# A 32×32 block transpose on the vector engine, with a round trip through DRAM, added to the kernel's preamble

A Trainium2 kernel in Tile, reviewed for correctness before it was run.

## The reference

~~~python
import math
import jax, jax.numpy as jnp
from jax import lax
import numpy as np
D_MODEL = 1024
BATCH = 1
SEQ = 2048
DEPTH = 1
HEAD_DIM = 64
CONV_WIDTH = D_MODEL // 2
CONV_GROUPS = CONV_WIDTH // HEAD_DIM
CONV_K = 3
LRU_WIDTH = D_MODEL
LRU_HEADS = LRU_WIDTH // HEAD_DIM
LRU_CONV_K = 4
LRU_C = 8.0
MIX_WIDTH = CONV_WIDTH + LRU_WIDTH
IN_COLS = 3 * CONV_WIDTH + 2 * LRU_WIDTH
D_FF = 4 * D_MODEL
EPS = 1e-6
kernel_name = "hymba_style_shortconv_rglru_block"
def rmsnorm(x, g):
    xf = x.astype(jnp.float32)
    y = xf * lax.rsqrt(jnp.mean(xf * xf, axis=-1, keepdims=True) + EPS)
    return (y * g.astype(jnp.float32)).astype(x.dtype)
def causal_dwconv(x, w):
    k_len = w.shape[0]
    s = x.shape[1]
    xp = jnp.pad(x, ((0, 0), (k_len - 1, 0), (0, 0)))
    y = w[0] * xp[:, 0:s]
    for k in range(1, k_len):
        y = y + w[k] * xp[:, k:k + s]
    return y
def block_diag_linear(x, w, b):
    bt, s, _ = x.shape
    xh = x.reshape(bt, s, LRU_HEADS, HEAD_DIM)
    y = jnp.einsum('bshi,hij->bshj', xh, w).reshape(bt, s, LRU_WIDTH)
    return y + b
def rg_lru(x, w_a, b_a, w_x, b_x, lam):
    r = jax.nn.sigmoid(block_diag_linear(x, w_a, b_a).astype(jnp.float32))
    i = jax.nn.sigmoid(block_diag_linear(x, w_x, b_x).astype(jnp.float32))
    log_a = -LRU_C * r * jax.nn.softplus(-lam.astype(jnp.float32))
    a = jnp.exp(log_a)
    mult = jnp.sqrt(-jnp.expm1(2.0 * log_a))
    bx = mult * (i * x.astype(jnp.float32))
    def combine(lhs, rhs):
        a1, b1 = lhs
        a2, b2 = rhs
        return a1 * a2, a2 * b1 + b2
    _, h = lax.associative_scan(combine, (a, bx), axis=1)
    return h.astype(x.dtype)
def setup_inputs(seed: int = 0) -> dict:
    key = jax.random.key(seed)
    ks = jax.random.split(key, 20)
    L = DEPTH
    nrm = jax.random.normal
    x = nrm(ks[0], (BATCH, SEQ, D_MODEL), jnp.float32)
    norm_mix_g = 1.0 + 0.02 * nrm(ks[1], (L, D_MODEL), jnp.float32)
    w_in = nrm(ks[2], (L, D_MODEL, IN_COLS), jnp.float32) * D_MODEL ** -0.5
    conv_w = nrm(ks[3], (L, CONV_K, CONV_WIDTH), jnp.float32) * CONV_K ** -0.5
    rnn_conv_w = nrm(ks[4], (L, LRU_CONV_K, LRU_WIDTH), jnp.float32) * LRU_CONV_K ** -0.5
    rnn_conv_b = 0.01 * nrm(ks[5], (L, LRU_WIDTH), jnp.float32)
    w_a = nrm(ks[6], (L, LRU_HEADS, HEAD_DIM, HEAD_DIM), jnp.float32) * HEAD_DIM ** -0.5
    b_a = 0.01 * nrm(ks[7], (L, LRU_WIDTH), jnp.float32)
    w_x = nrm(ks[8], (L, LRU_HEADS, HEAD_DIM, HEAD_DIM), jnp.float32) * HEAD_DIM ** -0.5
    b_x = 0.01 * nrm(ks[9], (L, LRU_WIDTH), jnp.float32)
    a_c = jax.random.uniform(ks[10], (L, LRU_WIDTH), jnp.float32, 0.9, 0.999)
    s = a_c ** (1.0 / LRU_C)
    lru_lambda = jnp.log(s) - jnp.log1p(-s)
    g_norm_conv = 1.0 + 0.02 * nrm(ks[11], (L, CONV_WIDTH), jnp.float32)
    g_norm_rnn = 1.0 + 0.02 * nrm(ks[12], (L, LRU_WIDTH), jnp.float32)
    w_out = nrm(ks[13], (L, MIX_WIDTH, D_MODEL), jnp.float32) * MIX_WIDTH ** -0.5
    norm_mlp_g = 1.0 + 0.02 * nrm(ks[14], (L, D_MODEL), jnp.float32)
    w_mlp_in = nrm(ks[15], (L, D_MODEL, D_FF), jnp.float32) * D_MODEL ** -0.5
    w_mlp_out = nrm(ks[16], (L, D_FF, D_MODEL), jnp.float32) * D_FF ** -0.5
    final_norm_g = 1.0 + 0.02 * nrm(ks[17], (D_MODEL,), jnp.float32)
    return {"x": x, "norm_mix_g": norm_mix_g, "w_in": w_in, "conv_w": conv_w,
            "rnn_conv_w": rnn_conv_w, "rnn_conv_b": rnn_conv_b,
            "w_a": w_a, "b_a": b_a, "w_x": w_x, "b_x": b_x,
            "lru_lambda": lru_lambda, "g_norm_conv": g_norm_conv,
            "g_norm_rnn": g_norm_rnn, "w_out": w_out, "norm_mlp_g": norm_mlp_g,
            "w_mlp_in": w_mlp_in, "w_mlp_out": w_mlp_out,
            "final_norm_g": final_norm_g}
def reference(x, norm_mix_g, w_in, conv_w, rnn_conv_w, rnn_conv_b, w_a, b_a,
              w_x, b_x, lru_lambda, g_norm_conv, g_norm_rnn, w_out,
              norm_mlp_g, w_mlp_in, w_mlp_out, final_norm_g):
    split_pts = [CONV_WIDTH, 2 * CONV_WIDTH, 3 * CONV_WIDTH,
                 3 * CONV_WIDTH + LRU_WIDTH]
    for l in range(DEPTH):
        h = rmsnorm(x, norm_mix_g[l])
        u = jnp.einsum('bsd,dc->bsc', h, w_in[l])
        gate_b, gate_c, v, x_r, g = jnp.split(u, split_pts, axis=-1)
        y_conv = gate_b * causal_dwconv(gate_c * v, conv_w[l])
        xr = causal_dwconv(x_r, rnn_conv_w[l]) + rnn_conv_b[l]
        y_rnn = rg_lru(xr, w_a[l], b_a[l], w_x[l], b_x[l], lru_lambda[l])
        y_rnn = y_rnn * jax.nn.gelu(g)
        y = jnp.concatenate([rmsnorm(y_conv, g_norm_conv[l]),
                             rmsnorm(y_rnn, g_norm_rnn[l])], axis=-1)
        x = x + jnp.einsum('bsc,cd->bsd', y, w_out[l])
        h = rmsnorm(x, norm_mlp_g[l])
        z = jnp.square(jax.nn.relu(jnp.einsum('bsd,df->bsf', h, w_mlp_in[l])))
        x = x + jnp.einsum('bsf,fd->bsd', z, w_mlp_out[l])
    return rmsnorm(x, final_norm_g)
_drawn_inputs = setup_inputs
def setup_inputs(seed=0):
    import zlib
    import numpy as np
    out = dict(_drawn_inputs(seed))
    spreads = {}
    factors = {'b_a': 28.086,
     'b_x': 21.869,
     'g_norm_conv': 82.129,
     'g_norm_rnn': 62.939,
     'norm_mlp_g': 13.776,
     'final_norm_g': 23.358}
    for name, (base, spread) in spreads.items():
        noise = np.random.default_rng([zlib.crc32(name.encode()), seed]).standard_normal(out[name].shape)
        drawn = base * np.exp(spread * noise) if base else spread * noise
        out[name] = __import__('jax').numpy.asarray(drawn.astype(out[name].dtype))
    for name, factor in factors.items():
        out[name] = (out[name] * factor).astype(out[name].dtype)
    return out
~~~

## The kernel before

This version passed the check below.

Parts that the change does not touch are left out, as marked.

~~~python
from contextlib import ExitStack, nullcontext
from itertools import chain
import concourse.bass as bass
import concourse.tile as tile
from concourse import mybir
from concourse._compat import with_exitstack
from concourse.masks import make_identity
F32 = mybir.dt.float32
F32R = mybir.dt.float32r
AF = mybir.ActivationFunctionType
ALU = mybir.AluOpType
MUL, ADD, SUB, MAX = ALU.mult, ALU.add, ALU.subtract, ALU.max
P = 128
SEQ = 2048
D = 1024
KD = D // P
TB = 512
NB = SEQ // TB
NT = TB // P
NLRU = 8
NCONV = 4
COL_B, COL_C, COL_V, COL_X, COL_G = 0, 512, 1024, 1536, 2560
DFF = 4096
NS = DFF // 512
EPS = 1e-6
TSLOTS = 27
WSLOTS = 15
WARM = 6
AHEAD = 2
# ... lines 30 to 32 left out
IN_AHEAD = 3
SOONER = 200
PERIOD = 4
BG_FROM = 10
ORDER = (1, 2, 6, 5, 7, 3, 4)
GAP = 0.12
NEAR = 0.05
LOADED = 1.28
MOVED = 1.36
LANDED = 1.4
SWITCH = 6
SOON = 6
TAIL = 20
T_ROOM = 15
LEADS = (0, 0, 2, 3, 2, 1, 2, 2, 2, 2, 2, 3, 2, 2)
IN_W = ((1, 1), (2, 0), (2, 1), (3, 0), (3, 1))
D_SPLIT = 9
D_CONV = 18
D_SIG = 8
LEAVE_XR = 1
LEAVE_SUM = 2
NEED_W = 6
SUMS_FROM = 45.0
FACTORS = {}
for k in range(2):
    for n in range(4):
        FACTORS.setdefault(12 + 8 * n + 4 * k, []).append((True, 2 + k, n))
        FACTORS.setdefault(17 + 8 * n + 4 * k, []).append((False, 2 + k, n))
    for n in range(3):
        FACTORS.setdefault(46 + k + 2 * n, []).append((False, 2 + k, 4 + 2 * n))
PAIR_UNITS = "c0 g1 v0 x0 x1 x2 g0 x3 g2 b0 g3 c1 v1 b1".split()
PAIR_ITEMS = "c0.0 g1.0 bc1 hv00 hv0.0 G1.0 g1.1 G0.0 c0.1 x0.1 x1.1 v0.1 G0.1 x2.1 G1.1 x2.0 "
PAIR_ITEMS += "g0.1 x3.1 G2.0 x3.0 g2.1 g2.0 G2.1 b0.1 G3.0 b0.0 g3.1 G3.1 c1.0 g3.0 v1.0 b1.0 "
PAIR_ITEMS += "sB0 v1.1 qA0 c1.1 b1.1 sp0 W0 qA1 W1"
SUM_AT = ("x2 x2 b0 x3 g3", "x1 x1 x2 g2 c1", "x0 x1 x2 x3 g3")
def KEEP(u, n):
    return 3 <= u < n + 3
ROWS = [
    ("norm_mix_g", 8),
    ("conv_w", 12),
    ("rnn_conv_w", 32),
    ("rnn_conv_b", 8),
    ("b_a", 8),
    ("b_x", 8),
    ("b_x_swapped", 8),
    ("lru_lambda", 8),
    ("g_norm_conv", 4),
    ("g_norm_rnn", 8),
]
@with_exitstack
def block_kernel(
    ctx: ExitStack,
    tc: tile.TileContext,
    x,
    w_in,
    w_out,
    w_mlp_in,
    w_mlp_out,
    final_norm_g,
    x_t,
    rows_t,
    gate_w,
    mlp_g_t,
    out,
):
    nc = tc.nc
    V = nc.vector
    x = x[0]
    w_in = w_in[0]
    w_out = w_out[0]
    w1 = w_mlp_in[0]
    w2 = w_mlp_out[0]
    outf = out[0]
    cp = ctx.enter_context(tc.tile_pool(name="cp", bufs=1))
    cp.tile([P, 120], F32, name="pad")
    hp = ctx.enter_context(tc.tile_pool(name="hp", bufs=2))
    tp = ctx.enter_context(tc.tile_pool(name="tp", bufs=TSLOTS))
    wp = ctx.enter_context(tc.tile_pool(name="wp", bufs=WSLOTS))
    xp = ctx.enter_context(tc.tile_pool(name="xp", bufs=3))
    sp = ctx.enter_context(tc.tile_pool(name="sp", bufs=4))
    rp = ctx.enter_context(tc.tile_pool(name="rp", bufs=1))
    dp = ctx.enter_context(
        tc.tile_pool(name="dp", bufs=2, space=bass.MemoryType.DRAM)
    )
    psp = ctx.enter_context(
        tc.tile_pool(name="psp", bufs=4, space=bass.MemoryType.PSUM)
    )
    elsewhere = set()
    def temp(name, shape=(P, 2, TB), dt=F32):
        if name in elsewhere:
            return wp.tile(list(shape), dt, tag="w", name=name)
        return tp.tile(list(shape), dt, tag="t", name=name)
    def wtile(name, shape, dt=F32):
        return wp.tile(list(shape), dt, tag="w", name=name)
    def psum(name, shape=(P, 2, TB)):
        return psp.tile(list(shape), F32, tag="ps", name=name)
    def wide(name, extra):
        return xp.tile([P, 2, TB + extra], F32, tag="x", name=name)
    def small(name):
        return sp.tile([P, NT], F32, tag=name, name=name)
    def src_col(w, col):
        v = w[:, col : col + 256].rearrange("(k p) c -> p k c", p=P)
        return [v[:, 0:4, :], v[:, 4:8, :]], (P, 4, 256)
    units = []
    PAIRED = 2
    UNITS = ("x0", "g0", "x1")
    UNITS += tuple(PAIR_UNITS)
    SECOND = ("x1", "x3", "g1", "g3", "c1", "v1", "b1")
    COLS = dict(x=COL_X, g=COL_G, c=COL_C, v=COL_V, b=COL_B)
    for nm in UNITS:
        units.append((nm, src_col(w_in, COLS[nm[0]] + 256 * int(nm[1]))))
    raws = {}
    splits = {}
    NU = len(UNITS) - 3
    cache = {}
    def put_by(u, tiles):
        cache[units[u][0]] = []
        for part in tiles:
            row = []
            for k, t in enumerate(part):
                if k == 0 and units[u][0] in SECOND:
                    row.append(None)
                    continue
                d = dp.tile(list(t.shape), F32, name="d_w")
                nc.sync.dma_start(d, t.bitcast(F32))
                row.append(d)
            cache[units[u][0]].append(row)
    def is_kept(u):
        return units[u][0] in cache
    cursor = [0]
    def load_tiles(srcs, shape, name, new):
        tiles = []
        for s in srcs:
            r = new(name, shape)
            nc.sync.dma_start(r, s)
            tiles.append(r)
        return tiles
    def split_into(hi, lo, src, lo_engine=None):
        nc.scalar.copy(hi, src)
        return (lo_engine or V).tensor_tensor(lo, src, hi.bitcast(F32), SUB).ins
    def load_unit(u):
        if u >= len(units) or u in raws or u in splits:
            return
        if not is_kept(u):
            raws[u] = load_tiles(*units[u][1], "raw", wtile)
            return
        shape = units[u][1][1]
        his, los = [], []
        for hi_d, lo_d in zip(*cache[units[u][0]]):
            for to, d, nm in ((his, hi_d, "w_hi"), (los, lo_d, "w_lo")):
                t = wtile(nm, shape, F32R)
                made_at["sp"] = nc.sync.dma_start(t.bitcast(F32), d).ins
                to.append(t)
        splits[u] = (his, los)
    def split_unit(u, lo_engine=None):
        if u >= len(units) or u in splits:
            return
        load_unit(u)
        if u in splits:
            return
        shape = units[u][1][1]
        his, los = [], []
        for r in raws.pop(u):
            hi = wtile("w_hi", shape, F32R)
            lo = wtile("w_lo", shape, F32R)
            split_into(hi, lo, r, lo_engine)
            his.append(hi)
            los.append(lo)
        splits[u] = (his, los)
    def take(nm, ahead=AHEAD, lo_engine=None):
        u = cursor[0]
        assert units[u][0] == nm, (units[u][0], nm)
        cursor[0] += 1
        for v in range(u + 1, u + ahead + 1):
            load_unit(v)
        if ahead and not (u + ahead + 1 < len(units) and is_kept(u + ahead + 1)):
            load_unit(u + ahead + 1)
        for v in range(u + 1, u + ahead + 1):
            if v < len(units) and units[v][0] == "oB1":
                with tc.high_priority(SOONER):
                    split_unit(v, lo_engine)
            else:
                split_unit(v, lo_engine)
        if KEEP(u, NU):
            put_by(u, splits[u])
        return splits.pop(u)
    def passes(s, m):
        return [(s[0], m[0]), (s[0], m[1]), (s[1], m[0])]
    def mm_cols(ps, w, h, j, ks=range(KD)):
        for k in ks:
            pl = passes(w, h)
            for i, (ws, hs) in enumerate(pl):
                nc.tensor.matmul(
                    ps[:, j, :],
                    ws[k // 4][:, k % 4, j * P : (j + 1) * P],
                    hs(k),
                    start=k == 0 and i == 0,
                    stop=k == KD - 1 and i == len(pl) - 1,
                )
    def whole(h):
        return tuple((lambda k, t=t: t[:, k, :]) for t in h)
    made = {}
    ident = cp.tile([P, P], F32, name="ident")
    make_identity(nc, ident)
    ones_raw = temp("ones_raw", (P, P))
    nc.gpsimd.memset(ones_raw, 1.0)
    warm = cp.tile([P, 1], F32, name="warm")
    nc.scalar.activation(warm, ones_raw[:, 0:1], AF.Sqrt)
    ones_r = cp.tile([P, P], F32R, name="ones_r")
    nc.scalar.copy(ones_r, ones_raw)
    ones = ones_r.bitcast(F32)
    xt = {}
    xtt = {}
    def load_x(b, ths=(0, 1)):
        for th in ths:
            for dh in range(2):
                r = temp("x")
                r0 = b * TB + th * 256
                nc.sync.dma_start(
                    r,
                    x[r0 : r0 + 256, dh * 512 : dh * 512 + 512].rearrange(
                        "(t p) d -> p t d", p=P
                    ),
                )
                xt[b, th, dh] = r
    def load_xt(b, qs=range(4)):
        for q in qs:
            r = temp("xT")
            nc.sync.dma_start(
                r,
                x_t[q * 256 : q * 256 + 256, b * TB : b * TB + TB].rearrange(
                    "(k p) s -> p k s", p=P
                ),
            )
            xtt[b, q] = r
    def x_half(b, t, dh):
        return xt[b, t // 2, dh][:, t % 2, :]
    def gain(src):
        g = temp("gain", (P, D))
        nc.sync.dma_start(g, src[None, :].broadcast_to([P, D]))
        return g
    def load_gates():
        r = temp("gate_raw", (P, NLRU, P))
        nc.sync.dma_start(r, gate_w.rearrange("p (c q) -> p c q", q=P))
        return r
    gates = []
    def split_gates(r):
        hi = temp("gate_hi", (P, NLRU, P), F32R)
        lo = temp("gate_lo", (P, NLRU, P), F32R)
        split_into(hi, lo, r)
        gates[:] = hi, lo, 0
    gates_kept = []
    def keep_gates():
        for t in gates[:2]:
            d = dp.tile([P, NLRU, P], F32, name="d_gate")
            nc.sync.dma_start(d, t.bitcast(F32))
            gates_kept.append(d)
    def half_gates(k):
        n = NLRU // 2
        t = temp("gate_half", (P, 2, n, P), F32R)
        for i, d in enumerate(gates_kept):
            nc.sync.dma_start(t[:, i].bitcast(F32), d[:, n * k : n * k + n, :])
        gates[:] = t[:, 0], t[:, 1], n * k
    def start_w(u, i):
        srcs, shape = units[u][1]
        raws.setdefault(u, []).extend(load_tiles(srcs[i : i + 1], shape, "raw", wtile))
    nrows = sum(n for _, n in ROWS)
    prm = cp.tile([P, nrows], F32, name="prm")
    nc.sync.dma_start(prm, rows_t)
    for q in range(4):
        if q % 2 == 0:
            raws.setdefault(0, []).append(wtile("raw", units[0][1][1]))
        ks = slice(2 * (q % 2), 2 * (q % 2) + 2)
        (nc.sync if q else nc.scalar).dma_start(
            raws[0][q // 2][:, ks, :], units[0][1][0][q // 2][:, ks, :]
        )
        r = temp("xT")
        for i in range(2):
            k0 = 256 * q + 128 * i
            nc.sync.dma_start(r[:, i, :], x_t[k0 : k0 + P, 0:TB])
        xtt[0, q] = r
    start_w(1, 0)
    start_w(1, 1)
    load_x(0)
    off = {}
    o = 0
    for nm, n in ROWS:
        off[nm] = o
        o += n
    gmix = prm[:, off["norm_mix_g"] : off["norm_mix_g"] + KD]
    def rstd_of(dst, v, n):
        a = small("rs_a")[:, :n]
        s = small("rs_s")[:, :n]
        q = small("rs_q")[:, :n]
        V.tensor_scalar(a, v, 1.0 / D, EPS, MUL, ADD)
        root = nc.scalar.activation(s, a, AF.Sqrt)
        V.reciprocal(s, s)
        if n == 1:
            V.scalar_tensor_tensor(q, s, a, s, MUL, MUL)
        else:
            V.tensor_mul(q, s, s)
            V.tensor_mul(q, q, a)
        V.tensor_scalar(q, q, -0.5, 1.5, MUL, ADD)
        V.tensor_mul(dst, s, q)
        return root.ins
    HALF = [slice(0, 512), slice(512, D)]
    def squares(b, ts):
        s2 = [small("s2_%d" % i)[:, : len(ts)] for i in range(2)]
        for i in range(2):
            for k, t in enumerate(ts):
                xv = x_half(b, t, i)
                nc.scalar.activation(xv, xv, AF.Square, accum_out=s2[i][:, k : k + 1])
        return s2
    def norm_rows(s2, n):
        rs = small("rs_x")[:, :n]
        V.tensor_add(s2[0], s2[0], s2[1])
        rstd_of(rs, s2[0], n)
        return rs
    def diagonal(rs, n):
        hi = temp("diag_hi", (P, n, P), F32R)
        lo = temp("diag_lo", (P, n, P), F32R)
        for k in range(n):
            f = rs[:, k : k + 1]
            V.tensor_scalar(hi[:, k, :], ident, f, None, MUL)
            V.scalar_tensor_tensor(lo[:, k, :], ident, f, hi[:, k, :].bitcast(F32), MUL, SUB)
        return hi, lo
    def diagonal_act(rs, n):
        hi = temp("diag_hi", (P, n, P), F32R)
        lo = temp("diag_lo", (P, n, P), F32R)
        for k in range(n):
            f = rs[:, k : k + 1]
            nc.scalar.activation(hi[:, k, :], ident, AF.Copy, scale=f)
            V.scalar_tensor_tensor(lo[:, k, :], ident, f, hi[:, k, :].bitcast(F32), MUL, SUB)
        return hi, lo
    def spread(diag, n, ps=None):
        if ps is None:
            ps = psum("bc", (P, n * P))
        for i, d in enumerate(diag):
            nc.tensor.matmul(
                ps, ones_r, d.rearrange("p n q -> p (n q)"), start=i == 0, stop=i == 1
            )
        return ps
    def scale_rows(r, k0, ps, n):
        for k in range(n):
            V.scalar_tensor_tensor(r[:, k, :], r[:, k, :], gmix[:, k0 + k : k0 + k + 1], ps, MUL, MUL)
    def new_h():
        return (
            hp.tile([P, KD, TB], F32R, tag="h", name="h_hi"),
            hp.tile([P, KD, TB], F32R, tag="h", name="h_lo"),
        )
    start_x = psum("start_x")
    row0 = temp("row0")
    with tc.manual_schedule(
        engines={nc.scalar.engine, nc.vector.engine, nc.tensor.engine}
    ):
        h = new_h()
        for _ in range(WARM):
            nc.tensor.matmul(start_x[:, 0, :P], ones_raw, ones_raw, start=True, stop=True)
        for _ in range(WARM):
            nc.tensor.matmul(start_x[:, 0, :P], ones_raw, ones_raw, start=True, stop=True)
        his = [wtile("w_hi", units[0][1][1], F32R) for _ in range(2)]
        los = [wtile("w_lo", units[0][1][1], F32R) for _ in range(2)]
        w = (his, los)
        for q in range(4):
            n, ks = q // 2, slice(2 * (q % 2), 2 * (q % 2) + 2)
            if q == 0:
                V.tensor_copy(his[n][:, ks], raws[0][n][:, ks])
            for k in (2 * q, 2 * q + 1):
                nc.scalar.activation(
                    h[0][:, k], xtt[0, q][:, k % 2], AF.Copy, scale=gmix[:, k : k + 1]
                )
                if q and k % 2 == 0:
                    nc.scalar.copy(his[n][:, ks], raws[0][n][:, ks])
                V.scalar_tensor_tensor(
                    h[1][:, k],
                    xtt[0, q][:, k % 2],
                    gmix[:, k : k + 1],
                    h[0][:, k].bitcast(F32),
                    MUL,
                    SUB,
                )
                if k % 2 == 0:
                    V.tensor_tensor(
                        los[n][:, ks], raws[0][n][:, ks], his[n][:, ks].bitcast(F32), SUB
                    )
        for q in range(4):
            for n, (a, c) in enumerate(((0, 0), (0, 1), (1, 0))):
                for k in (2 * q, 2 * q + 1):
                    for j in range(2):
                        nc.tensor.matmul(
                            start_x[:, j],
                            w[a][k // 4][:, k % 4, j * P : (j + 1) * P],
                            h[c][:, k],
                            start=k == 0 and n == 0,
                            stop=k == KD - 1 and n == 2,
                        )
        raws.pop(0)
        cursor[0] = 1
        split_unit(1)
        w = take("g0", ahead=0)
        load_unit(2)
        s2 = squares(0, range(NT))
        split_unit(2)
        diag = diagonal(norm_rows(s2, NT), NT)
        start_g = psum("start_g")
        hk = whole(h)
        mm_cols(start_g, w, hk, 0, ks=range(4))
        mm_cols(start_g, w, hk, 1, ks=range(4))
        mm_cols(start_g, w, hk, 0, ks=range(4, KD))
        mm_cols(start_g, w, hk, 1, ks=range(4, KD))
        w = take("x1", ahead=0)
        start_x1 = psum("start_x1")
# ... lines 445 to 460 left out
    sp4 = cp.tile(L8, F32, name="sp4")
    sp8 = cp.tile(L8, F32, name="sp8")
    l_neg = cp.tile(L8, F32, name="l_neg")
    l_u = cp.tile(L8, F32, name="l_u")
    def softplus_begin():
        l_abs = cp.tile(L8, F32, name="l_abs")
# ... lines 467 to 469 left out
    def softplus_end():
        l_d, l_w, l_w2, l_s = (cp.tile(L8, F32, name="l_" + n) for n in ("d", "w", "w2", "s"))
# ... lines 472 to 484 left out
    halo = cp.tile([P, NLRU, 3], F32, name="halo")
    haloc = cp.tile([P, NCONV, 2], F32, name="haloc")
    state = cp.tile([P, NLRU, 1], F32, name="state")
# ... lines 488 to 509 left out
    def spill(nm, t):
        d = dp.tile(list(t.shape), F32, name="d_" + nm)
        made_at["sp"] = nc.sync.dma_start(d, t).ins
        return d
    def refill(nm, d):
        t = temp(nm, tuple(d.shape))
        made_at["sp"] = nc.sync.dma_start(t, d).ins
        return t
    def split_new(src, new, nm, lo_engine=None):
# ... lines 519 to 523 left out
    class Up:
# ... lines 525 to 529 left out
        def load(self, fs=range(2)):
# ... lines 531 to 533 left out
            for f in fs:
                pair = []
                for h in range(2):
                    r = wtile("w1", (P, 4, 256))
                    nc.sync.dma_start(r, v[f, h])
                    pair.append(r)
                if f == 0:
# ... lines 541 to 629 left out
    class Down:
# ... lines 631 to 636 left out
        def load(self, a, home=None):
# ... lines 638 to 642 left out
            for n, (nm, (f, e)) in enumerate(order):
                t = temp("w2") if home is None else home[:, n]
                nc.sync.dma_start(t, v[f, e])
                self.b[a, nm] = t
        def fetch(self, i, a, Z):
# ... lines 648 to 732 left out
    class Finish:
# ... lines 734 to 787 left out
        def send(self, t, half, queue=None):
            r0 = self.b * TB + t * P
            (queue or nc.sync).dma_start(outf[r0 : r0 + P, HALF[half]], x_half(self.b, t, half))
        def row_first(self, t, queue=None):
            xv = x_half(self.b, t, self.dh)
# ... lines 793 to 865 left out
    bcs = [cp.tile([P, TB], F32, name="bcs%d" % i) for i in range(2)]
    factors = {}
    nxt = {}
    def next_rows(b, n):
        r = temp("xq")
        r0, c0 = b * TB + n // 2 * 256, n % 2 * 512
        nc.sync.dma_start(
            r, x[r0 : r0 + 256, c0 : c0 + 512].rearrange("(t p) d -> p t d", p=P)
        )
# ... lines 875 to 957 left out
    def pair_mixers(h, end, st):
# ... lines 959 to 966 left out
        T_ADD, T_HALF, T_TAP, T_FIRST, T_SCAN = 1.14, 0.61, 0.665, 0.44, 1.19
        T_CAST, T_ACT, T_OUT, T_UNIT = 0.955, 0.61, 0.93, 5.45
        SIG, TANH, EXP, SQRT, GELU = ("s",), ("s", "e", "g"), ("e",), ("q",), ("g",)
# ... lines 970 to 1311 left out
        def out_weights(g):
            W = [P, 2, TB]
            due = [0.0]
            def fetched(at, *wanted):
# ... lines 1316 to 1319 left out
                for kh, dh in wanted:
# ... lines 1321 to 1323 left out
                    v = w_out[row : row + 256, :].rearrange("(j p) n -> p j n", p=P)
                    nc.sync.dma_start(t, v[:, :, 512 * dh : 512 * dh + 512])
                    tiles.append(t)
                return tiles
            def put(i, src):
# ... lines 1329 to 1334 left out
                for t in (hi.bitcast(F32), src):
                    d = dp.tile(W, F32, name="d_sum")
                    nc.sync.dma_start(d, t)
                    row.append(d)
                    flow.free("t", 1, flow.moved(1, flow.clock["V"]))
# ... lines 1340 to 1440 left out
    HALVES = {
# ... lines 1442 to 1444 left out
    PORDER = ("x0", "g0", "x1", "g1", "c", "v", "b")
    sums_of = {}
    in_mlp = []
    def prepare_sums():
        tt = V.tensor_tensor
        W = [P, 4, 256]
        def load(nm, f, k):
            t = xp.tile(W, F32, tag="x", name="w_in")
            unit = HALVES[nm][f]
            nc.sync.dma_start(t, src_col(w_in, COLS[unit[0]] + 256 * int(unit[1]))[0][k])
            return t
        def split(src):
# ... lines 1457 to 1459 left out
        def put(nm, i, hi, src):
            row = []
            for t in (hi.bitcast(F32), src):
                d = dp.tile(W, F32, name="d_sum")
                nc.sync.dma_start(d, t)
                row.append(d)
            sums_of[nm, i] = row
# ... lines 1467 to 1491 left out
    OUT_ROWS = (("oB0", "oB1", "oA0"), ("oB2", "oB3", "oA1"))
# ... lines 1493 to 1496 left out
    class In(Up):
        def load(self, i):
# ... lines 1499 to 1504 left out
            for d, nm in zip(ds, ("w_hi", "w_lo")):
                t = wtile(nm, (P, 4, 256), F32R)
                nc.sync.dma_start(t.bitcast(F32), d)
                row.append(t)
            self.ready[i] = tuple(row)
    LAST = (6, 7, 4, 5, 3)
    def mixers2(b, H, rest, st):
# ... lines 1512 to 1540 left out
        def spill_y(y):
            d = dp.tile(list(y.shape), F32, name="d_y")
# ... lines 1543 to 1769 left out
    H = {}
# ... lines 1771 to 1780 left out
    def first_operands():
        r = []
        for i in (1, 2):
            w = hp.tile([P, 2, 4, TB], F32R, tag="h", name="H%d" % i)
# ... lines 1785 to 1805 left out
    def rows(name, n):
        return rp.tile([P, n], F32, tag=name, name=name)
# ... lines 1808 to 1827 left out
    class WOut:
# ... lines 1829 to 1831 left out
        def load(self, i, g):
            row = []
            for n in range(2):
                t = wtile("w_o", (P, 2, TB), F32R)
                nc.sync.dma_start(t.bitcast(F32), out_sums[i, g][n])
                row.append(t)
            self.w[i, g] = row
# ... lines 1839 to 1861 left out
    def load_x_half(b, dh):
        for th in range(2):
            r = temp("x")
            r0 = b * TB + th * 256
            nc.sync.dma_start(
                r,
                x[r0 : r0 + 256, dh * 512 : dh * 512 + 512].rearrange("(t p) d -> p t d", p=P),
# ... lines 1869 to 1874 left out
    gm = cp.tile([P, KD], F32, name="gm")
    def pair_before_mlp(b, ups, by_hand):
# ... lines 1877 to 1925 left out
        B = (0, 1)
        Y = [None, None]
        s1 = {}
        def fetch(k, prs):
            for pr in prs:
                nc.sync.dma_start(y[k, pr // 2, pr % 2], st["yB"][k][pr])
        def homes():
            for k in range(2):
                raws_y = hp.tile([P, 4, 2, TB], F32, tag="h", name="y_raw")
# ... lines 1935 to 1967 left out
        X = []
# ... lines 1969 to 2042 left out
        TORDER = (0, 2, 1, 3)
# ... lines 2044 to 2060 left out
        Y = [psum("wo_w") for _ in range(2)]
# ... lines 2062 to 2155 left out
    def mlp(b, ups, r0, r1, t2, rest, xs, turns_at, prepared):
        Z = {}
# ... lines 2158 to 2162 left out
        for n in range(-LEAD1, len(seq)):
# ... lines 2164 to 2197 left out
            if s == NS - 1:
                if i in (1, 2):
# ... lines 2200 to 2202 left out
                    downs[0].load(i - 1, hp.tile([P, 4, 2, 512], F32, tag="h", name="w2_first"))
# ... lines 2204 to 2281 left out
    for b in range(0, NB, 2):
        ups = [Up(s, b < PAIRED or s == NS - 1) for s in range(NS)]
        with ExitStack() as stack:
            by_hand = lambda: stack.enter_context(
                tc.manual_schedule(
                    engines={nc.tensor.engine, nc.scalar.engine, nc.vector.engine}
                )
            )
# ... lines 2290 to 2293 left out
_INS = ["x", "w_in", "w_out", "w_mlp_in", "w_mlp_out", "final_norm_g",
        "x_t", "rows_t", "gate_w", "mlp_g_t"]
_OUTS = [((1, 2048, 1024), "float32")]
def kernel(**inputs):
# ... lines 2298 to 2321 left out
    for name in _INS:
# ... lines 2323 to 2325 left out
        args.append(nc.dram_tensor(f"in_{name}_dram", a.shape, _mybir.dt.from_np(a.dtype), kind="ExternalInput").ap())
    for i, (shape, dtype) in enumerate(_OUTS):
        dt = _mybir.dt.from_np(_np.dtype(dtype))
        args.append(nc.dram_tensor(f"out_{i}_dram", shape, dt, kind="ExternalOutput").ap())
# ... lines 2330 to 2334 left out
~~~

## The change

The added code tries a way of transposing on the chip. The vector engine transposes 32×32 blocks of a known all-ones tile into a strided staging tile, which is stored whole to a DRAM tile. Four loads, one per group of 32 partitions, then bring the blocks back with block row and block column exchanged, which would complete a full transpose. The results go to scratch tiles that nothing else reads, so the block's own computation is meant to stay as it was.

~~~diff
--- before.py
+++ after.py
@@ -240,8 +240,20 @@
     nc.scalar.activation(warm, ones_raw[:, 0:1], AF.Sqrt)
     ones_r = cp.tile([P, P], F32R, name="ones_r")
     nc.scalar.copy(ones_r, ones_raw)
     ones = ones_r.bitcast(F32)
+    tst = temp("tst", (P, P))
+    tsv = temp("tsv", (P, 2, 4, P))
+    nc.vector.transpose(tsv[:, 0, :, 0:32], ones_raw.rearrange("p (c j) -> p c j", j=32))
+    tsd = dp.tile([P, 2, 4, P], F32, name="tsd")
+    nc.vector.memset(tsv[:, 1], 0.0)
+    nc.sync.dma_start(tsd, tsv)
+    tsw = temp("tsw", (P, 2, 4, P))
+    for g in range(4):
+        nc.sync.dma_start(
+            tsw[32 * g : 32 * g + 32],
+            tsd.rearrange("(a i) k g j -> g i k a j", a=4)[g],
+        )
     xt = {}
     xtt = {}
     def load_x(b, ths=(0, 1)):
         for th in ths:
~~~

## The check

The check is the build for the chip, then a run in the instruction-level simulator with its race detector on. The run must end, and the outputs must be finite and agree with the reference within bounds. The ways it can end:

A. it passes
B. a data race: two accesses to the same memory (SBUF, PSUM or DRAM) that nothing orders, a PSUM bank conflict among them
C. a semaphore race: a wait that different increments can meet, or an increment or clear that is not ordered with a wait and can change what the wait sees
D. deadlock or hang: instructions wait on each other for ever, whether the build finds the cycle, the simulator stops, or the run times out
E. NaN or inf turns up in an output or on the way
F. wrong values: finite, but they differ from the reference by more than the check allows
G. a read of memory that was never written or still holds another tile's data, or an access out of bounds
H. the build refuses the kernel: no space, an operand or instruction that the hardware rules do not allow, or a check of the builder such as low-precision accumulation
I. the chip stops the program with an error

## The review, before the run

**Effect on the output.** `tsw`, `tsv` and `tsd` are used only in the new lines, and `tst` is never used. No existing operand changes, so wrong finite values are very unlikely. What can fail is the build of the new instructions, or a check on what they read.

**The reload DMA.** The source is `tsd.rearrange("(a i) k g j -> g i k a j", a=4)[g]`.
- `tsd` is `[128, 2, 4, 128]`, with word strides a=32768, i=1024, k=512, g=128, j=1.
- After `[g]` the source is i: 32×1024, k: 2×512, a: 4×32768, j: 128×1.
- The destination `tsw[32 * g : 32 * g + 32]` is 32 partitions of (2, 4, 128), so the shapes agree and nothing leaves the tensor.
- On the DRAM side i and k fold into 64×512. On the SBUF side i is the partition dim and cannot fold with k, while (k a j) is one run of 1024.
- If the builder wants one common shape for both sides, that shape has four dims: 32, 2, 4, 128.

Every other DMA whose pattern is visible needs at most three: `"(k p) c -> p k c"`, `"(t p) d -> p t d"`, `"(j p) n -> p j n"`. This is the only visible one whose two sides would need four dims in one common shape. No page at hand states a limit, but nothing visible in the passing version shows that four are accepted. The loop over `g` removes one dim out of five.

**The transpose operands.** The output `tsv[:, 0, :, 0:32]` is 128 × 4 × 32 with a step of 128 words, and the input is a 3-D view of `ones_raw`. The Trainium skill's VectorE page allows 32×32 blocks, and 128 partitions × 128 elements divide evenly. Whether the builder takes 3-D patterns here is a smaller unknown.

**Uninitialised bytes.** `tsv` holds 1024 words per partition.
- The transpose writes 4×32 = 128 of them.
- `nc.vector.memset(tsv[:, 1], 0.0)` writes 512 more.
- `tsv[:, 0, :, 32:128]`, which is 384 words, is never written.
- `nc.sync.dma_start(tsd, tsv)` reads all 1024.

The slot is fresh at this point because `ones_raw` is still live in another one, so those words are the simulator's NaN fill rather than an earlier tile's bytes. They travel to DRAM and on to `tsw`, and no engine computes on them. If the build goes through, a check on DMA reads or on non-finite data stops the run here; without such a check, the NaN is dead.

**Ordering.** `ones_raw` comes from the gpsimd memset, and the transpose depends on it. The store depends on the transpose and on the memset of `tsv`. The four loads depend on the store through the DRAM tile, the same store-then-load pattern as `put_by` and `load_unit`. The four writes to `tsw` cover disjoint partitions. Tile generates all the semaphores. Safe.

**Slots.** `(P, 2, 4, P)` fp32 is 4 KiB per partition, the same as `(P, 2, TB)`, so the tag does not grow. Early on, `ones_raw`, `tsv`, `tsw`, four `xT`, four `x` and `row0` make 12 of 27 slots. `tsv` and `tsw` are released after their last DMA. `tst` is never written, so it should take no slot; `pad` is a precedent for an unwritten tile. The store may hold up the first loads on the sync queue, which costs only time.

**PSUM and numerics.** PSUM is untouched, and no output depends on the new values.

**Least trusted place.** The four-dim reload is trusted least because the build meets it before any simulation. The partly written `tsv` comes next.

Chances: A 0.22, B 0.02, C 0.01, D 0.04, E 0.10, F 0.01, G 0.20, H 0.39, I 0.01.

Forecast: H

## The result

The version read memory that it had not written, or went out of bounds.

~~~text
RuntimeError: Attempt to read data for sbuf tensor tsv_94 (id: 10) accessed memory that's partially uninitialized
~~~

## The repair

A later version passed the same check. Against the failing version:

~~~diff
--- before.py
+++ after.py
@@ -240,18 +240,19 @@
     nc.scalar.activation(warm, ones_raw[:, 0:1], AF.Sqrt)
     ones_r = cp.tile([P, P], F32R, name="ones_r")
     nc.scalar.copy(ones_r, ones_raw)
     ones = ones_r.bitcast(F32)
     tst = temp("tst", (P, P))
     tsv = temp("tsv", (P, 2, 4, P))
     nc.vector.transpose(tsv[:, 0, :, 0:32], ones_raw.rearrange("p (c j) -> p c j", j=32))
     tsd = dp.tile([P, 2, 4, P], F32, name="tsd")
     nc.vector.memset(tsv[:, 1], 0.0)
+    nc.vector.memset(tsv[:, 0, :, 32:], 0.0)
     nc.sync.dma_start(tsd, tsv)
     tsw = temp("tsw", (P, 2, 4, P))
     for g in range(4):
         nc.sync.dma_start(
             tsw[32 * g : 32 * g + 32],
             tsd.rearrange("(a i) k g j -> g i k a j", a=4)[g],
         )
     xt = {}
     xtt = {}
~~~

## Why

**The fault.** `tsv = temp("tsv", (P, 2, 4, P))` has 2 × 4 × 128 = 1024 fp32 words in each partition. Two instructions write it before it is read.

- `nc.vector.transpose(tsv[:, 0, :, 0:32], ...)` writes 4 × 32 = 128 words, all in the first half.
- `nc.vector.memset(tsv[:, 1], 0.0)` writes 4 × 128 = 512 words, the whole second half.

Together they write 640 words. The other 384, which are `tsv[:, 0, :, 32:128]`, have no writer. They lie in four runs of 96 words, one behind each 32-word piece of the transpose output.

The next line is `nc.sync.dma_start(tsd, tsv)`. Its source is the whole tile, so the store reads all 1024 words, the 384 unwritten ones included.

The tool reports this for "sbuf tensor tsv_94" and calls the memory "partially uninitialized". That fits a source in which 640 of 1024 words were written. The message names the tensor and not the instruction, but this store is the only reader of `tsv`. The lines left out are shared with the earlier passing version, which has no such tile.

Ordering plays no part. Tile orders the store behind the transpose and the memset, and that wait is useless for words that nothing writes. The four reloads into `tsw` come after the store, so they are not the first fault.

**The repair.** One line removes it: `nc.vector.memset(tsv[:, 0, :, 32:], 0.0)`. It writes 4 × 96 = 384 words, exactly the missing set, and it stands before the store. The count becomes 128 + 512 + 384 = 1024. The slice does not overlap the transpose output, so the transposed values survive.

This is a cure for the read: every byte that the store moves now has a defined value. Those zeros have no meaning in the transpose. They are padding that travels to `tsd` and `tsw`.

Everything else in the addition is the same in the version that passed. The 3-D operands of the transpose and the reload through `tsd.rearrange("(a i) k g j -> g i k a j", a=4)[g]` are therefore accepted by the builder. The unused `tst` stays and does no harm.

**What remains open.** Whether the round trip yields a correct full transpose is not shown by any run. The source is all ones, so exchanging rows and columns leaves the values alike, and nothing reads `tsw`. A store limited to the written words would also avoid the read. That alternative is not run, and the reloads would then have to be limited to match, or they would read unwritten words of `tsd`.

## On a chip

By the code, a chip would copy whatever lay in those 384 words of each partition to `tsd` and on to `tsw`, and the output would not change because nothing reads `tsw`. Nothing shown says that the chip objects to such a read, so here probably only the checker does; a kernel that used the padding would compute on stale data.

## The review in hindsight

The review found the cause and counted it exactly: 384 words of `tsv[:, 0, :, 32:128]` never written, and `nc.sync.dma_start(tsd, tsv)` reading all 1024. It then chose H at 0.39 and left G at 0.20.

What went wrong is the weight given to "nothing visible in the passing version shows that four are accepted". It turned the absence of an example into the leading risk, although the review itself said that "No page at hand states a limit". The repaired version keeps the reload unchanged and passes, so the builder accepts it.

The second slip is leaving it open whether such reads are checked: "without such a check, the NaN is dead". That is right about the value, but the fault is the read itself, and the list of endings already names a read of memory that was never written. A hole proved by arithmetic from a few adjacent lines deserved more weight than a limit that no line or page supported.

The remarks on ordering and on the unwritten `tst` agree with the repaired version, which leaves both as they were and passes.

## What to carry to other kernels

When a tile is filled piece by piece and then moved whole, add up the words of the writing slices, counting overlaps once, and compare the sum with what the DMA reads; here 128 + 512 fell short of 1024. A DMA store is a read of its source, so padding that no computation uses must still be written, or the transfer narrowed to the written part. Data that never reaches an output is checked all the same. Rank a hole that can be counted above a builder limit that nothing states.
